# A change to a kernel

A Trainium2 kernel in raw Bass. Each change is traced through the code before it is run; then its result is given, and at the end why.

## The inputs

From the reference program:

~~~python
D_MODEL = 1024
BATCH = 1
SEQ = 256
DEPTH = 2
GRID_W = 64
CTX_LEN = 256
N_MIXERS = 2
N_A_LAYERS = (DEPTH + 1) // 2
N_B_LAYERS = DEPTH // 2
D_FF = 2816
N_MOD = 9
EPS = 1e-6
ROPE_BASE = 10000.0
Q_BLOCK = 128
NEG_INF = -1e30
A_HEADS = 8
A_HEAD_DIM = 64
A_V_DIM = 2 * A_HEAD_DIM
A_QKV_COLS = 3 * A_HEADS * A_V_DIM
A_WIDTH = A_HEADS * A_V_DIM
B_Q_HEADS = 16
B_KV_HEADS = 4
B_HEAD_DIM = 64
B_GROUP = B_Q_HEADS // B_KV_HEADS
B_QKV_COLS = (B_Q_HEADS + 2 * B_KV_HEADS) * B_HEAD_DIM
B_WIDTH = B_Q_HEADS * B_HEAD_DIM
WINDOW = 128
BAND_BLOCK = 128
DEPTH_2 = 1
N_HEADS_DIL = 6
N_HEADS_MOBA = 6
N_HEADS_MEM = 4
N_HEADS_MIX = N_HEADS_DIL + N_HEADS_MOBA + N_HEADS_MEM
HEAD_DIM = D_MODEL // N_HEADS_MIX
W_DIL = N_HEADS_DIL * HEAD_DIM
W_MOBA = N_HEADS_MOBA * HEAD_DIM
W_MEM = N_HEADS_MEM * HEAD_DIM
MIX_WIDTH = W_DIL + W_MOBA + W_MEM
IN_WIDTH = 3 * W_DIL + 3 * W_MOBA + W_MEM
DIL_CONFIGS = ((128, 1), (512, 4), (2048, 16))
MOBA_BLOCK = 256
MOBA_TOPK = 3
def setup_inputs(seed=0):
    out = dict(first_inputs(seed))
    for name, value in second_inputs(seed + 1).items():
        if name != "x":
            out[name + "_2"] = value
    return out
def setup_inputs(seed=0):
    import zlib
    import numpy as np
    out = dict(_drawn_inputs(seed))
    spreads = {}
    factors = {'a_q_gain': 2.822,
     'a_k_gain': 2.705,
     'b_q_gain': 7.103,
     'b_k_gain': 7.031,
     'b_sink': 8.0,
     'qg_dil_2': 5.651,
     'kg_dil_2': 5.344,
     'qg_moba_2': 5.583,
     'kg_moba_2': 5.316,
     'qg_mem_2': 4.609,
     'kg_mem_2': 4.853,
     'g_memtok_2': 3.481,
     'og_dil_2': 15.614,
     'og_moba_2': 15.169,
     'og_mem_2': 20.372,
     'g_ffn_2': 11.875}
    for name, (base, spread) in spreads.items():
        noise = np.random.default_rng([zlib.crc32(name.encode()), seed]).standard_normal(out[name].shape)
        drawn = base * np.exp(spread * noise) if base else spread * noise
        out[name] = jnp.asarray(drawn.astype(out[name].dtype))
    for name, factor in factors.items():
        out[name] = (out[name] * factor).astype(out[name].dtype)
    return out
~~~

## The kernel

This version passes the check below. Parts that the changes do not touch are left out, as marked.

~~~python
from contextlib import ExitStack
import concourse.bass as bass
from concourse import mybir
F32 = mybir.dt.float32
F32R = mybir.dt.float32r
F16 = mybir.dt.float16
U32 = mybir.dt.uint32
ACT = mybir.ActivationFunctionType
ALU = mybir.AluOpType
AX_X = mybir.AxisListType.X
P = 128
D = 1024
KC = D // P
NT = 256
HALVES = 2
FC = 22
WO_T = 3
R = 4
AHEAD = 3
# ... lines 20 to 27 left out
STRIP = 32
# ... lines 29 to 33 left out
BATCH_MAX = 10
SIDE_ADDS = 4 * ADA_TILES
C_AT = 2 * (BATCH_MAX - 1)
# ... lines 37 to 44 left out
EARLY_CHUNKS = ROUTE_CHUNKS + SPREAD_GROUPS
# ... lines 46 to 57 left out
def stream_plan():
    at, first = 0, {}
# ... lines 60 to 65 left out
        first[name] = at
# ... lines 67 to 78 left out
def ring_plan():
    at, first = 0, {}
# ... lines 81 to 86 left out
        first[name] = at
# ... lines 88 to 93 left out
def split_at(t):
    return t - max(0, min(t, ADA_TO) - ADA_FROM)
# ... lines 96 to 98 left out
def program(nc, w_stream, x_in, mem_in, small_in, const_in, rope_in, fan_in, mask_in, bias_in, sub_in, gelu_dram, out):
    with ExitStack() as ctx:
        def sb(name, shape, at, dt=F32):
            return nc.alloc_sbuf_tensor_at(name, shape, dt, offset=at)
        def sem(name):
            return ctx.enter_context(nc.semaphore(name))
# ... lines 105 to 107 left out
        w_hi = sb("w_hi", [P, R, D], base + 16 * KB, F32R)
        w_lo = sb("w_lo", [P, R, D], base + 32 * KB, F32R)
        X = sb("X", [P, HALVES, KC, NT], base + 48 * KB)
        H = sb("H", [P, HALVES, 2, KC, NT], base + 64 * KB, F32R)
# ... lines 112 to 115 left out
        act_hi = sb("act_hi", [P, FC, 2 * NT], arena, F32R)
        act_lo = sb("act_lo", [P, FC, 2 * NT], arena + 44 * KB, F32R)
# ... lines 118 to 144 left out
        stage_raw = sb("stage_raw", [P, 2, 512], scratch)
        stage_sq = sb("stage_sq", [P, 2, 512], scratch + 4 * KB)
        stage_rs = sb("stage_rs", [P, 2, 512], scratch + 8 * KB)
        stage_y = sb("stage_y", [P, 2, 512], scratch + 12 * KB)
# ... lines 149 to 186 left out
        bank = [ctx.enter_context(nc.psum_tensor(f"bank{n}", [P, 512], F32)) for n in range(8)]
        in_loaded = sem("in_loaded")
        x_loaded = sem("x_loaded")
        rows_ready = sem("rows_ready")
        turned = sem("turned")
        mod_stored = sem("mod_stored")
        cs_ready = sem("cs_ready")
        mod_ready = sem("mod_ready")
# ... lines 195 to 200 stand in the diff
        sq_ready = sem("sq_ready")
        x_squared = sem("x_squared")
        x_added = sem("x_added")
        x_summed = sem("x_summed")
        sq_used = sem("sq_used")
        x_sq_ready = sem("x_sq_ready")
# ... lines 207 to 223 left out
        silu_done = sem("silu_done")
# ... lines 225 to 244 left out
        def h_ap(kind, c, halves):
            return H[:, :, kind, c, :] if halves == "LC" else H[:, "LC".index(halves), kind, c, :]
# ... lines 247 to 261 left out
        for name, halves, groups, src, (scale, shift), summed in (
                ("pre0", "LC", whole, x_src("LC"), modulated(0, 0, 1), False),
                ("mix_a", "LC", whole, x_src("LC"), modulated(0, 3, 4), True),
                ("post0", "LC", whole, x_src("LC"), modulated(0, 6, 7), True),
                ("pre1", "LC", whole, x_src("LC"), modulated(1, 0, 1), True),
                ("mix_b", "LC", whole, x_src("LC"), modulated(1, 3, 4), True),
# ... lines 268 to 289 left out
        def piece_count(u, m, half=None):
# ... lines 291 to 308 left out
        def next_splits(stage, u, m):
            per = WO_T if stage[:2] == "wo" else 1
# ... lines 311 to 329 left out
        PROJ = {
# ... lines 331 to 371 left out
        STRIPS = {"wi0": bank[4], "pair_a": bank[5], "wi1": bank[4], "wi2": bank[4]}
# ... lines 373 to 385 left out
        def wi_steps(engine, f, step, unrolled=False):
            n, last = hosts(f), FC // 2
# ... lines 388 to 421 left out
        def _(sp):
            for to, src in ((small[:, :], small_in), (consts[:, :, :], const_in)):
                sp.dma_start(to, src).then_inc(in_loaded, 16)
# ... lines 425 to 429 left out
            def load_tile(stage, at, i=0):
# ... lines 431 to 434 left out
                if not isinstance(i, int):
                    if is_ada(t):
                        sp.wait_ge(tile_used, t + 1 - R + R * i)
                    else:
                        sp.wait_ge(lo_ready, split_at(t) + 1 - R + R * i)
                elif t >= R:
                    if is_ada(t - R):
                        sp.wait_ge(tile_used, t + 1 - R)
                    else:
                        sp.wait_ge(lo_ready, split_at(t - R) + 1)
# ... lines 445 to 499 left out
        def _(act):
            chain = [0]
            def link(ins):
                chain[0] += 1
                ins.then_inc(act_chain, 1)
                act.wait_ge(act_chain, chain[0])
            def split(t, i=0, per=0):
                if isinstance(i, int):
                    t, per = t + per * i, 0
# ... lines 509 to 511 left out
                act.wait_ge(raw_loaded[s], 16 * (t // R + 1) + 16 * (per // R) * i)
                if t >= R or per:
                    act.wait_ge(tile_used, t - R + 1 + per * i)
                nc.scalar.activation(w_hi[:, s, :], raw[:, s, :], ACT.Copy).then_inc(hi_ready, 1)
            def batch_out(host):
                if host[:2] == "wi":
                    act.wait_ge(part_summed, groups_before(int(host[2:]) + 1))
                else:
                    act.wait_ge(tile_used, ada_first(HOSTED[host][-1]) + ADA_TILES)
# ... lines 521 to 556 left out
            def norm(name, before={}):
# ... lines 558 to 577 left out
                if n["summed"]:
                    act.wait_ge(x_sums_ready, sums_before(n["update"]) + 1)
# ... lines 580 to 583 left out
                else:
                    at = 0
                    for g, (chunks, size) in enumerate(n["groups"]):
                        for c in chunks:
# ... lines 588 to 590 left out
                            nc.scalar.activation(cols(stage_sq[:, at % 2, :], hv), n["src"](c), ACT.Square,
# ... lines 592 to 604 left out
            def squares(update, m, halves):
                act.wait_ge(x_done, piece_count(update, m, halves[0]))
                if m >= 3:
                    act.wait_ge(acc_ready, acc_count(update, min(m - 2, added_rows(update)[-1])))
                src = X[:, :, m, :] if halves == "LC" else X[:, "LC".index(halves), m, :]
                to = squares_of(m)[:, half_cols(halves)]
                nc.scalar.activation(to.rearrange("p (a n) -> p a n", a=2) if halves == "LC" else to, src, ACT.Square,
                                     scale=D ** -0.5).then_inc(x_sq_ready, 1)
            def rows_out(update, m, tiles):
                halves, n = UPDATES[update]
# ... lines 615 to 617 left out
                squares(update, m, halves if m < KC - n else "L")
            def ffn(f, halves, update):
# ... lines 620 to 622 left out
                    act.wait_ge(mem_loaded, 16)
                    ins = nc.scalar.activation(mem_squares[:, :, :], mem[:, :, :], ACT.Square, scale=D ** -0.5)
                    ins.then_inc(mem_sq, 1)
                link(nc.scalar.activation(tiny[:, 8:9], tiny[:, 0:1], ACT.Silu))
                def chunks(i, side, done):
                    for jj in range(2):
                        t = t0 + 2 * jj
# ... lines 630 to 638 stand in the diff
                                             ).then_inc(act_hi_ready, 1)
                    if f == 0 and isinstance(i, int) and i == 0:
                        act.wait_ge(mem_sums, 1)
                        nc.scalar.activation(mem_rs[:, :], bank[6][:, 0:NT], ACT.Sqrt, bias=tiny[:, 0:1]
                                             ).then_inc(mem_root, 1)
                        link(nc.scalar.activation(tiny[:, 8:9], tiny[:, 0:1], ACT.Silu))
                wi_steps(act, f, chunks)
                root_table()
                for m in range(KC):
                    rows_out(update, m, next_splits(f"wo{f}", update, m))
            def project(stage, early=None):
# ... lines 650 to 660 left out
                for k, t in enumerate(tiles):
                    w = width(t["halves"])
                    if stage != "qkv_b" or k + AHEAD < len(tiles):
                        split(t0 + k + AHEAD)
                    if early and k == len(tiles) - 1:
                        early(0)
                    act.wait_ge(tile_used, t0 + k + 1)
# ... lines 668 to 673 left out
                    ins = nc.scalar.activation(stage_raw[:, k % 2, 0:w], proj_bank(k)[:, 0:w], ACT.Copy)
# ... lines 675 to 690 left out
            def attend_a():
                def exps(u):
                    p, q = units_a[u]
                    lo, hi = unit_keys("pair_a", q)
# ... lines 695 to 702 left out
                def copies(u):
                    p, q = units_a[u]
                    lo, hi = unit_keys("pair_a", q)
# ... lines 706 to 727 left out
                last = len(units_a)
# ... lines 729 to 750 left out
            def attention(pair):
                plan = PAIRS[pair]
                units, per = plan["units"], plan["per"]
                def exps(u):
                    p, q = units[u]
                    lo, hi = unit_keys(pair, q)
# ... lines 757 to 768 left out
                def copies(u):
                    p, q = units[u]
                    lo, hi = unit_keys(pair, q)
# ... lines 772 to 858 left out
            nc.scalar.activation(H[:, 1, 0, :, :], mem[:, :, :], ACT.Copy).then_inc(mem_split, 1)
# ... lines 860 to 882 left out
            def gelu_out(i, q, first=False, at=0):
                act.wait_ge(tile_used, t0 + at + q + 1 + R * i)
# ... lines 885 to 931 left out
            def hi_of(c, b):
                act.wait_ge(of("peer", "w_ready"), c + 1)
                nc.scalar.activation(pw_hi[:, b, :], pw[:, b, :], ACT.Copy).then_inc(of("peer", "w_hi"), 1)
# ... lines 935 to 938 left out
            def early_v(i, q, last):
                if not (last and q == R - 1):
                    act.wait_ge(tile_used, t1 + q + R * i)
# ... lines 942 to 953 left out
            for b in range(2):
                split(t2 + b + AHEAD)
                act.wait_ge(tile_used, t2 + b + 1)
                gelu_of(EARLY_CHUNKS + b, b)
                hi_of(EARLY_CHUNKS + b, b)
            def two_chunks(i):
                for b in range(2):
# ... lines 961 to 963 left out
                    act.wait_ge(tile_used, t + 1 + 4 * i)
                    gelu_of(c, b)
                    split(t + 1 + AHEAD, i, 4)
                    act.wait_ge(tile_used, t + 2 + 4 * i)
# ... lines 968 to 971 left out
            act.wait_ge(tile_used, N_RING)
# ... lines 973 to 976 left out
        def _(dve):
            chain = [0]
            def link(ins):
                chain[0] += 1
                ins.then_inc(dve_chain, 1)
                dve.wait_ge(dve_chain, chain[0])
            def split(t, i=0, per=0):
                if isinstance(i, int):
                    t, per = t + per * i, 0
# ... lines 986 to 988 left out
                dve.wait_ge(hi_ready, split_at(t) + 1 + per * i)
                nc.vector.tensor_tensor(w_lo[:, s, :], raw[:, s, :], w_hi[:, s, :].bitcast(F32), ALU.subtract
                                        ).then_inc(lo_ready, 1)
            def batch_store(host):
# ... lines 993 to 996 left out
                src = STRIPS[host][:, 0:8 * n].rearrange("p (j n v) -> p n j v", j=4, v=2)
                nc.vector.tensor_tensor(to, src, added[:, :, :, None].to_broadcast([P, n, 4, 2]), ALU.add
                                        ).then_inc(mod_stored, 1)
            def start_store(b):
                dve.wait_ge(turned, b + 1)
                to, added = modulation(0, len(ADA_ORDER))
                src = bank[6 + b][:, 0:16].rearrange("p (j n v) -> p n j v", j=4, v=2)
# ... lines 1004 to 1008 left out
            def norm(name, after={}):
# ... lines 1010 to 1012 left out
                def low(c):
# ... lines 1014 to 1027 left out
                            ins = nc.vector.scalar_tensor_tensor(out=cols(z_buf(c), hv), in0=n["src"](c),
                                                                 scalar=n["scale"](c, 0), in1=cols(rs, hv),
                                                                 op0=ALU.mult, op1=ALU.mult)
                        else:
                            ins = nc.vector.tensor_tensor(cols(z_buf(c), hv), n["src"](c), cols(rs, hv), ALU.mult)
# ... lines 1033 to 1039 left out
            def norm_by_halves(name, split_next, rest_of_update):
# ... lines 1041 to 1049 left out
                def low(step):
# ... lines 1051 to 1053 left out
                    nc.vector.tensor_tensor(H[:, half, 1, c, :], stage_y[:, c % 2, half_cols("LC"[half])],
                                            H[:, half, 0, c, :].bitcast(F32), ALU.subtract).then_inc(hl_ready, 1)
# ... lines 1056 to 1060 left out
                low(0)
                split(split_next[-1])
                z(2)
                low(1)
                rest_of_update()
                z(3)
                low(2)
                z(4)
                low(3)
                z(5)
                low(4)
                turn_rs(1)
                for step in range(6, 2 * KC):
                    z(step)
                    low(step - 1)
                low(2 * KC - 1)
            def update(m, half, src, gate):
                return nc.vector.scalar_tensor_tensor(out=X[:, half, m, :], in0=src, scalar=gate, in1=X[:, half, m, :],
                                                      op0=ALU.mult, op1=ALU.add)
            def add_squares(u, m):
                dve.wait_ge(x_sq_ready, piece_count(u, m))
                w = width(UPDATES[u][0])
                nc.vector.tensor_tensor(stage_sq[:, 0, 0:w], stage_sq[:, 0, 0:w], squares_of(m)[:, 0:w], ALU.add
                                        ).then_inc(acc_ready, 1)
            def late_rows(stage, u, half, gate, per):
                for m in range(KC - late(u), KC):
                    if half == "L":
                        dve.wait_ge(half_done, late_count(u, m))
                    else:
                        dve.wait_ge(tile_used, RING[stage] + per * (m + 1))
                    update(m, "LC".index(half), late_bank(u, m, half)[:, half_cols(half)],
                           gate(m, "LC".index(half))).then_inc(x_done, 1)
            def rows_out(stage, u, gate, per):
                halves, n = UPDATES[u]
                for m in range(KC):
                    for t in next_splits(stage, u, m)[0]:
                        split(t)
                    if m - 1 in added_rows(u):
# ... lines 1099 to 1106 stand in the diff
            def ffn(f, layer, which, halves, up):
                w = width(halves)
                t0, t1 = RING[f"wi{f}"], RING[f"wo{f}"]
                def side_tile(j, n):
                    before = groups_before(f)
                    dve.wait_ge(side_loaded[n % 2], 16 * (2 * before + n // 2 + 1) + 32 * j)
                    for k in range(2):
                        for v in range(2):
                            add = 4 * n + 2 * k + v
                            src, scale = ada_side[:, n % 2, k * 512:(k + 1) * 512], cs[:, 2 * n + k, C_AT + v:C_AT + v + 1]
                            if add >= 2:
                                dve.wait_ge(side_added, SIDE_ADDS * before + add - 1 + SIDE_ADDS * j)
                                ins = nc.vector.scalar_tensor_tensor(out=part[:, v, :], in0=src, scalar=scale,
                                                                     in1=part[:, v, :], op0=ALU.mult, op1=ALU.add)
                            else:
                                if not (isinstance(j, int) and before + j == 0):
                                    dve.wait_ge(part_summed, before + j)
                                ins = nc.vector.tensor_scalar(part[:, v, :], src, scale, None, ALU.mult)
                            ins.then_inc(side_added, 1)
                def chunks(i, side, done):
                    for jj in range(2):
# ... lines 1128 to 1144 stand in the diff
                            side_tile(side, 2 * jj + 1)
                    if f == 0 and isinstance(i, int) and i == 0:
                        dve.wait_ge(mem_root, 1)
                        link(nc.vector.reciprocal(mem_rs[:, :], mem_rs[:, :]))
                        for c in range(KC):
                            ins = nc.vector.scalar_tensor_tensor(out=mem[:, c, :], in0=mem[:, c, :],
                                                                 scalar=sm("g_mem", c), in1=mem_rs[:, :],
# ... lines 1152 to 1169 left out
            def project(stage, early=None):
# ... lines 1171 to 1178 left out
                def scaled(k):
# ... lines 1180 to 1185 left out
                    to = stage_y[:, y % 2, 0:w] if t["rope"] else dest(t)
                    nc.vector.scalar_tensor_tensor(out=to, in0=stage_raw[:, k % 2, 0:w], scalar=sm(t["gain"]), in1=rs,
                                                   op0=ALU.mult, op1=ALU.mult).then_inc(of(stage, "y_ready"), 1)
                def second(k):
# ... lines 1190 to 1196 left out
                    src = bank[4 + z % 2][:, 0:w]
# ... lines 1198 to 1259 left out
            def attend_a():
                def maxima(u):
                    p, q = units_a[u]
                    lo, hi = unit_keys("pair_a", q)
# ... lines 1264 to 1271 left out
                def weigh(u):
                    p, q = units_a[u]
                    lo, hi = unit_keys("pair_a", q)
# ... lines 1275 to 1283 left out
                def o_squares(p):
                    dve.wait_ge(of("pair_a", "o_sq"), p + 1)
                    nc.vector.tensor_reduce(o_sums[:, p, :], stage_sq[:, p % 2, :].rearrange("p (q e) -> p q e", q=4),
                                            AX_X, ALU.add).then_inc(of("pair_a", "o_summed"), 1)
# ... lines 1288 to 1301 left out
                def low(c):
# ... lines 1303 to 1309 left out
                last = len(units_a)
# ... lines 1311 to 1342 left out
            def attention(pair):
                plan = PAIRS[pair]
                units, per = plan["units"], plan["per"]
                def maxima(u):
                    p, q = units[u]
                    lo, hi = unit_keys(pair, q)
# ... lines 1349 to 1356 left out
                    for c in range(2):
                        src = bank[2 * b + c][:, 0:n]
                        head = 2 * p + c
                        if pair == "pair_b":
                            add, least = mask[:, q, :], sm("sink", head)
                        else:
                            add = bias[:, head, q, :] if head < 12 else zeros[:, 0:NT]
# ... lines 1364 to 1371 left out
                def weigh(u):
                    p, q = units[u]
                    lo, hi = unit_keys(pair, q)
# ... lines 1375 to 1385 left out
                def low(p):
# ... lines 1387 to 1417 left out
            nc.vector.tensor_reduce(strip_sum[:, :], ident.rearrange("p (n w) -> p w n", w=STRIP)[:, 0:C_AT + 2, :], AX_X,
                                    ALU.add).then_inc(cs_ready, 1)
# ... lines 1420 to 1427 left out
            def first_norm():
# ... lines 1429 to 1440 left out
                def low(c):
# ... lines 1442 to 1526 left out
            def route_low(n):
                t = RING["peer"] + AHEAD + n
                if n == 0 or n - 1 not in own_lows:
                    dve.wait_ge(lo_ready, split_at(t))
# ... lines 1531 to 1595 left out
            dve.wait_ge(lo_ready, split_at(RING["peer"] + ROUTE_CHUNKS + AHEAD))
            def onehots(i, q, first):
# ... lines 1598 to 1601 left out
                for n in range(TOKENS_PER_GROUP):
                    nc.vector.tensor_scalar(spread2[:, q % 2, n, :], iota16[:, :], idx_T[:, 1, bass.ds(tok + n, 1)], None,
                                            ALU.is_equal)
                    for part in range(2):
                        gate = idx_T[:, 2, bass.ds(tok + n, 1)] if part == 0 else gate_lo[:, bass.ds(tok + n, 1)]
# ... lines 1607 to 1617 left out
            def weight(c, b, src):
                nc.vector.tensor_tensor(pw[:, b, :], src, G[:, c, :], ALU.mult).then_inc(of("peer", "w_ready"), 1)
            def weight_low(c, b):
                dve.wait_ge(of("peer", "w_hi"), c + 1)
                nc.vector.tensor_tensor(pw_lo[:, b, :], pw[:, b, :], pw_hi[:, b, :].bitcast(F32), ALU.subtract
                                        ).then_inc(of("peer", "w_lo"), 1)
# ... lines 1624 to 1656 left out
            dve.wait_ge(tile_used, N_RING)
# ... lines 1658 to 1660 left out
            for c in range(KC):
                dve.wait_ge(of("peer", "out_turned"), c - c % 2 + 2)
                nc.vector.tensor_tensor(X[:, 0, c, :], X[:, 0, c, :],
                                        bank[4 + c // 2][:, (c % 2) * NT:(c % 2 + 1) * NT], ALU.add).then_inc(of("peer", "out_ready"), 1)
        @block.gpsimd
        def _(pool):
            def norm_by_halves(name):
                n = NORMS[name]
                for step in range(2 * KC):
                    half, c = step // KC, step % KC
                    cut = half_cols("LC"[half])
# ... lines 1672 to 1674 left out
                    nc.gpsimd.tensor_scalar(stage_y[:, c % 2, cut], z_buf(c)[:, cut], n["scale"](c, half),
                                            n["shift"](c, half), ALU.mult, ALU.add).then_inc(y_ready, 1)
            def norm(name):
                n = NORMS[name]
                for c in range(KC):
# ... lines 1680 to 1682 left out
                    for b in range(len(n["halves"])):
                        half = "LC".index(n["halves"][b])
                        cut = slice(b * NT, (b + 1) * NT)
                        ins = nc.gpsimd.tensor_scalar(stage_y[:, c % 2, cut], z_buf(c)[:, cut], n["scale"](c, half),
                                                      n["shift"](c, half), ALU.mult, ALU.add)
                    ins.then_inc(y_ready, 1)
            def project(stage):
                for t in PROJ[stage]:
# ... lines 1691 to 1696 left out
                    nc.gpsimd.tensor_tensor(stage_z[:, 1, 0:w], stage_y[:, y % 2, 0:w], rope[:, 0, 0:w], ALU.mult
                                            ).then_inc(of(stage, "cos_ready"), 1)
            def low_parts(steps):
                for n in steps:
                    t = RING["peer"] + AHEAD + n
                    if n == steps[0]:
                        pool.wait_ge(lo_ready, split_at(t))
                    pool.wait_ge(hi_ready, split_at(t) + 1)
                    nc.gpsimd.tensor_tensor(w_lo[:, t % R, :], raw[:, t % R, :], w_hi[:, t % R, :].bitcast(F32),
                                            ALU.subtract).then_inc(lo_ready, 1)
            for name in ("mix_a", "qkv_a", "post0", "pre1", "mix_b", "qkv_b", "post1"):
# ... lines 1708 to 1720 left out
            for steps in POOL_LOWS:
                low_parts(steps)
        @block.tensor
        def _(pe):
            def passes(to, s, block_at, hi, lo, first, last):
                cut = slice(block_at * P, (block_at + 1) * P)
# ... lines 1727 to 1732 stand in the diff
                    ins = passes(to[:, 0:width(halves)], t % R, k, h_ap(0, k, halves), h_ap(1, k, halves),
                                 k == 0, k == KC - 1)
                ins.then_inc(tile_used, 1)
            def strips(to, n, tile, row, first):
                for k in range(2):
                    at = STRIP * ((2 * n + k) % 4)
                    ins = nc.tensor.matmul(to[at:at + STRIP, :], cs[:, 2 * n + k, C_AT - 2 * row:C_AT - 2 * row + STRIP],
                                           tile[:, k * 512:(k + 1) * 512], start=first and n < 2, stop=n >= 2, skip_group_check=True)
# ... lines 1741 to 1756 left out
            def side_sum(f, j):
                to, first = STRIPS[f"wi{f}"], 2 * BATCH_MAX - 1
                pe.wait_ge(side_added, SIDE_ADDS * (groups_before(f) + j + 1))
                for v in range(2):
                    for half in range(2):
                        at, cut = STRIP * (2 * v + half), slice(half * NT, (half + 1) * NT)
                        ins = nc.tensor.matmul(to[at:at + STRIP, cut], row_pick[:, first - 2 * j - v:first - 2 * j - v + STRIP],
                                               part[:, v, cut], start=j == 0, stop=j == hosts(f) - 1, skip_group_check=True)
# ... lines 1765 to 1768 left out
            def ada_product(pair, g, tiles):
# ... lines 1770 to 1773 left out
                for n in tiles:
                    strips(STRIPS[pair], n, raw[:, (ada_first(g) + n) % R, :], row, row == 0).then_inc(tile_used, 1)
# ... lines 1776 to 1786 left out
            def x_sums(update, half):
                direct = range(KC - max(1, late(update)), KC)
                cut = half_cols(half)
                pe.wait_ge(acc_ready, acc_count(update, added_rows(update)[-1]))
                nc.tensor.matmul(sums_bank(half)[:, cut], ones, stage_sq[:, 0, cut], start=True, stop=False,
                                 skip_group_check=True)
                for m in direct:
                    pe.wait_ge(x_sq_ready, piece_count(update, m, half[0]))
                    ins = nc.tensor.matmul(sums_bank(half)[:, cut], ones, squares_of(m)[:, cut], start=False,
                                           stop=m == KC - 1, skip_group_check=True)
                ins.then_inc(x_sums_ready, 1)
            def first_by_halves(name, targets, t0):
                n = NORMS[name]
                for step in range(2 * KC):
                    half, k = step // KC, step % KC
                    pe.wait_ge(hl_ready, n["chunk_at"] + step + 1)
                    for at, to in enumerate(targets):
                        if step == 0:
                            pe.wait_ge(lo_ready, split_at(t0 + at) + 1)
                        ins = passes(to[:, half_cols("LC"[half])], (t0 + at) % R, k, h_ap(0, k, "LC"[half]),
                                     h_ap(1, k, "LC"[half]), k == 0, k == KC - 1)
                        if step == 2 * KC - 1:
                            ins.then_inc(tile_used, 1)
                    if step == 1:
                        x_sums(n["update"], "C")
            def first_products(name, targets, t0, halves):
                if NORMS[name]["by_halves"]:
                    first_by_halves(name, targets, t0)
                    return
                pe.wait_ge(lo_ready, split_at(t0) + len(targets))
                if name in ("post1", "ffn_c"):
                    keep_warm(bank[3], 3)
                w = width(halves)
# ... lines 1820 to 1827 stand in the diff
                t0 = RING["wi0"]
                for k in chunks:
                    pe.wait_ge(hl_ready, k + 1)
                    for n in range(AHEAD):
                        if k == 0:
                            pe.wait_ge(lo_ready, split_at(t0 + n) + 1)
                        ins = passes(bank[n][:, :], (t0 + n) % R, k, h_ap(0, k, "LC"), h_ap(1, k, "LC"), k == 0, k == KC - 1)
                        if k == KC - 1:
                            ins.then_inc(tile_used, 1)
            def ffn(f, name, halves, update):
                w = width(halves)
                t0, t1 = RING[f"wi{f}"], RING[f"wo{f}"]
                def steps(i, side, done):
                    if isinstance(i, int) and i == 0:
                        if f:
                            first_products(name, bank[0:AHEAD], t0, halves)
                        else:
                            first_chunks(range(2, KC))
                        if f == 0:
                            pe.wait_ge(mem_sq, 1)
                            for c in range(KC):
# ... lines 1849 to 1858 stand in the diff
                            batch_turn(f"wi{f}")
                wi_steps(pe, f, steps, True)
                if f == 0:
                    pe.wait_ge(mem_root, 1)
                if hosts(f):
                    pe.wait_ge(mod_stored, BATCH[f"wi{f}"] + 1)
                def row(m, half, sums_at=None):
                    cut = half_cols(half)
                    whole_row = m < KC - late(update)
                    to = bank[4 + m % 4] if whole_row else late_bank(update, m, half)
                    for kk in range(WO_T):
                        t = t1 + WO_T * m + kk
                        pe.wait_ge(lo_ready, split_at(t) + 1)
# ... lines 1872 to 1878 stand in the diff
                            ins.then_inc(tile_used, 1)
                    if not whole_row and half == "L":
                        ins.then_inc(half_done, 1)
                rows(update, row)
            def rows(update, row):
                halves, n = UPDATES[update]
                for m in range(KC - n):
                    if m >= 4:
                        pe.wait_ge(x_done, piece_count(update, m - 4))
                    row(m, halves)
                for half in "LC" if n else ():
                    for m in range(KC - n, KC):
                        pe.wait_ge(x_done, piece_count(update, m - 4 if half == "L" else 4 + m - (KC - n)))
                        row(m, half, 3 if half == "C" and m == KC - n else None)
                if not n:
                    x_sums(update, halves)
            def project(stage, name=None, early=None):
                tiles = PROJ[stage]
                t0 = RING[stage]
                if name:
                    first_products(name, [proj_bank(k) for k in range(AHEAD)], t0, tiles[0]["halves"])
                def tile_product(k):
# ... lines 1901 to 1906 left out
                    product(proj_bank(k), t0 + k, tiles[k]["halves"])
# ... lines 1908 to 1916 left out
                def rotation(k):
# ... lines 1918 to 1925 left out
                    if t["kind"] == "v":
                        for b in range(w // P):
                            ins = nc.tensor.transpose(to[:, b * P:(b + 1) * P], stage_raw[:, k % 2, b * P:(b + 1) * P],
# ... lines 1929 to 1968 left out
            def attend_a():
                last = PROJ["qkv_a"][-1]
                pe.wait_ge(of("qkv_a", "y_ready"), last["y"])
                pe.wait_ge(of("qkv_a", "z_ready"), last["z"])
                def scores(u):
                    p, q = units_a[u]
                    lo, hi = unit_keys("pair_a", q)
# ... lines 1976 to 1982 left out
                def transposes(u):
                    p, q = units_a[u]
                    lo, hi = unit_keys("pair_a", q)
# ... lines 1986 to 1992 left out
                def values(p):
# ... lines 1994 to 1997 left out
                    for q in range(4):
                        cut = slice(q * P, (q + 1) * P)
                        first = unit_keys("pair_a", q)[0] // P
# ... lines 2001 to 2004 left out
                last = len(units_a)
# ... lines 2006 to 2020 left out
            def turn_heads(heads):
                for c in heads:
# ... lines 2023 to 2025 left out
                    for q in range(4):
                        cut = slice(q * P, (q + 1) * P)
                        ins = nc.tensor.transpose(head_bank(c)[:, cut], Q[:, c, cut], ident)
                    ins.then_inc(of("pair_a", "o_turned"), 1)
            def first_heads(targets, t0):
                turn_heads(range(4))
                for k in range(KC):
                    pe.wait_ge(of("pair_a", "ol_ready"), k + 1)
                    for n, to in enumerate(targets):
                        if k == 0:
                            pe.wait_ge(lo_ready, split_at(t0 + n) + 1)
                        ins = passes(to[:, :], (t0 + n) % R, k, h_ap(0, k, "LC"), h_ap(1, k, "LC"), k == 0, k == KC - 1)
                        if k == KC - 1:
                            ins.then_inc(tile_used, 1)
                    if k + 4 < KC:
                        turn_heads(range(k + 4, k + 5))
            def attention(pair):
                plan = PAIRS[pair]
                units, per, stage = plan["units"], plan["per"], plan["proj"]
                tiles = PROJ[stage]
                q_of = Qc if pair == "pair_c" else Q
                def scores(u):
                    p, q = units[u]
                    lo, hi = unit_keys(pair, q)
# ... lines 2050 to 2067 left out
                def transposes(u):
                    p, q = units[u]
                    lo, hi = unit_keys(pair, q)
# ... lines 2071 to 2080 left out
                def values(u):
# ... lines 2082 to 2088 left out
                    cut = slice(q * P, (q + 1) * P)
# ... lines 2090 to 2099 left out
                def first(u):
# ... lines 2101 to 2116 left out
            def project_out(stage, halves, update, name=None):
# ... lines 2118 to 2122 left out
                def row(m, half, sums_at=None):
# ... lines 2124 to 2129 left out
                    pe.wait_ge(lo_ready, split_at(t0 + m) + 1)
# ... lines 2131 to 2135 left out
                    ins.then_inc(half_done if half == "L" else tile_used, 1)
# ... lines 2137 to 2155 left out
            first, steps = attention("pair_b")
# ... lines 2157 to 2162 left out
            first, steps = attention("pair_c")
# ... lines 2164 to 2182 left out
            for n in range(3):
                for t in range(2):
                    src = sel[:, n, t, :] if n < 2 else gate_tok[:, t, :]
# ... lines 2186 to 2215 left out
            def down(t, c, b, i=0, per=0, first=False):
                pe.wait_ge(lo_ready, split_at(t) + 1 + per * i)
                pe.wait_ge(of("peer", "w_lo"), c + 1)
# ... lines 2219 to 2225 left out
                ins.then_inc(tile_used, 1)
# ... lines 2227 to 2241 left out
            for c in range(KC):
                dh, cut = c // 4, slice(c * P, (c + 1) * P)
# ... lines 2244 to 2248 left out
def kernel(**inputs):
# ... lines 2250 to 2268 left out
    first = EARLY_CHUNKS
# ... lines 2270 to 2343 left out
~~~

## The check

Each version is built for the chip and then run in the instruction-level simulator with its race detector on. The run must end, and the outputs must be finite and agree with the reference within bounds. A version can fail by a data race, a semaphore race, a deadlock, NaN or inf, wrong values, a read of memory that it has not written, or a refusal by the build. The simulator fills memory that was never written with NaN and refuses most reads of bytes that still belong to an earlier tile. The race detector takes semaphore waits and drains, with what follows from them, as order. Queue order serves between TensorE's matmuls and transposes, except in the row-tile case below; on another engine it does not order a compute instruction's write after an earlier compute instruction's read, whatever the distance. It also counts as data races, when nothing orders them, two engines on one PSUM bank and 32-partition quadrant, reads included; two matmuls from different row tiles of one tiling mode into one bank and quadrant; and two Pool instructions in which different Q7 cores both read or both write the same 16 partitions, the cores being counted from each operand's start partition. A wait on an engine's compute instruction covers its earlier compute instructions. Most reads of SBUF or PSUM bytes last written under another tensor's name are refused, padding included.

## Change 1, to the kernel above

~~~diff
--- before.py
+++ after.py
@@ -195,6 +195,7 @@
         mem_split = sem("mem_split")
         raw_loaded = [sem(f"raw_loaded{s}") for s in range(R)]
         hi_ready = sem("hi_ready")
+        gate_added = sem("gate_added")
         lo_ready = sem("lo_ready")
         tile_used = sem("tile_used")
         x_done = sem("x_done")
@@ -630,9 +631,13 @@
                         if done and jj == 1:
                             batch_out(f"wi{f}")
                         split(t + AHEAD, i, 4)
-                        act.wait_ge(tile_used, t + 1 + 4 * i)
-                        nc.scalar.activation(stage_raw[:, jj, 0:w], bank[2 * jj][:, 0:w], ACT.Silu
-                                             ).then_inc(silu_done, 1)
+                        if f == 3:
+                            act.wait_ge(gate_added, 2 * i + jj + 1)
+                            src = stage_y[:, jj, NT:2 * NT]
+                        else:
+                            act.wait_ge(tile_used, t + 1 + 4 * i)
+                            src = bank[2 * jj][:, 0:w]
+                        nc.scalar.activation(stage_raw[:, jj, 0:w], src, ACT.Silu).then_inc(silu_done, 1)
                         split(t + 1 + AHEAD, i, 4)
                         act.wait_ge(a_ready, FC * f + 2 * i + jj + 1)
                         nc.scalar.activation(act_hi[:, 2 * i + jj, 0:w], stage_y[:, jj, 0:w], ACT.Copy
@@ -1099,8 +1104,12 @@
                         add_squares(u, m - 1)
                     if m < KC - n:
                         dve.wait_ge(tile_used, RING[stage] + per * (m + 1))
-                        for half in range(len(halves)):
-                            ins = update(m, half, bank[4 + m % 4][:, half * NT:(half + 1) * NT], gate(m, half))
+                        if stage == "wo3":
+                            link(update(m, 0, bank[4 + m % 4][:, 0:NT], gate(m, 0)))
+                            ins = update(m, 0, bank[4 + m % 4][:, NT:2 * NT], gate(m, 0))
+                        else:
+                            for half in range(len(halves)):
+                                ins = update(m, half, bank[4 + m % 4][:, half * NT:(half + 1) * NT], gate(m, half))
                         ins.then_inc(x_done, 1)
                 if n:
                     late_rows(stage, u, "L", gate, per)
@@ -1128,17 +1137,32 @@
                         t = t0 + 2 * jj
                         j = FC * f + 2 * i + jj
                         split(t + AHEAD, i, 4)
+                        if f == 3:
+                            dve.wait_ge(tile_used, t + 1 + 4 * i)
+                            nc.vector.tensor_reduce(stage_y[:, jj, NT:2 * NT],
+                                                    bank[2 * jj][:, :].rearrange("p (a n) -> p n a", a=2), AX_X, ALU.add
+                                                    ).then_inc(gate_added, 1)
                         split(t + 1 + AHEAD, i, 4)
                         if done and jj == 1:
                             batch_store(f"wi{f}")
-                        dve.wait_ge(silu_done, j + 1)
-                        dve.wait_ge(tile_used, t + 2 + 4 * i)
-                        nc.vector.tensor_tensor(stage_y[:, jj, 0:w], stage_raw[:, jj, 0:w], bank[2 * jj + 1][:, 0:w],
+                        if f == 3:
+                            dve.wait_ge(tile_used, t + 2 + 4 * i)
+                            link(nc.vector.tensor_reduce(stage_raw[:, jj, NT:2 * NT],
+                                                         bank[2 * jj + 1][:, :].rearrange("p (a n) -> p n a", a=2), AX_X,
+                                                         ALU.add))
+                            dve.wait_ge(silu_done, j + 1)
+                            linear = stage_raw[:, jj, NT:2 * NT]
+                        else:
+                            dve.wait_ge(silu_done, j + 1)
+                            dve.wait_ge(tile_used, t + 2 + 4 * i)
+                            linear = bank[2 * jj + 1][:, 0:w]
+                        nc.vector.tensor_tensor(stage_y[:, jj, 0:w], stage_raw[:, jj, 0:w], linear,
                                                 ALU.mult).then_inc(a_ready, 1)
                         if side is not None:
                             side_tile(side, 2 * jj)
                         dve.wait_ge(act_hi_ready, j + 1)
-                        nc.vector.tensor_tensor(act_lo[:, 2 * i + jj, 0:w], stage_y[:, jj, 0:w],
+                        low = act_hi[:, 2 * i + jj, NT:2 * NT] if f == 3 else act_lo[:, 2 * i + jj, 0:w]
+                        nc.vector.tensor_tensor(low, stage_y[:, jj, 0:w],
                                                 act_hi[:, 2 * i + jj, 0:w].bitcast(F32), ALU.subtract
                                                 ).then_inc(act_lo_ready, 1)
                         if side is not None:
@@ -1727,6 +1751,15 @@
                 nc.tensor.matmul(to, w_hi[:, s, cut], hi, start=first, stop=False, skip_group_check=True)
                 nc.tensor.matmul(to, w_hi[:, s, cut], lo, start=False, stop=False, skip_group_check=True)
                 return nc.tensor.matmul(to, w_lo[:, s, cut], hi, start=False, stop=last, skip_group_check=True)
+            def wide_passes(to, s, block_at, both, hi, first, last):
+                cut = slice(block_at * P, (block_at + 1) * P)
+                nc.tensor.matmul(to[:, :], w_hi[:, s, cut], both, start=first, stop=False, skip_group_check=True)
+                return nc.tensor.matmul(to[:, 0:NT], w_lo[:, s, cut], hi, start=False, stop=last, skip_group_check=True)
+            def wide_product(to, t, i=0, per=0):
+                pe.wait_ge(lo_ready, t + 1 + per * i)
+                for k in range(KC):
+                    ins = wide_passes(to, t % R, k, H[:, 0, :, k, :], h_ap(0, k, "L"), k == 0, k == KC - 1)
+                ins.then_inc(tile_used, 1)
             def product(to, t, halves, i=0, per=0):
                 pe.wait_ge(lo_ready, split_at(t) + 1 + per * i)
                 for k in range(KC):
@@ -1820,8 +1853,11 @@
                 for k in range(KC):
                     pe.wait_ge(hl_ready, NORMS[name]["chunk_at"] + k + 1)
                     for n, to in enumerate(targets):
-                        ins = passes(to[:, 0:w], (t0 + n) % R, k, h_ap(0, k, halves), h_ap(1, k, halves), k == 0,
-                                     k == KC - 1)
+                        if name == "post1":
+                            ins = wide_passes(to, (t0 + n) % R, k, H[:, 0, :, k, :], h_ap(0, k, "L"), k == 0, k == KC - 1)
+                        else:
+                            ins = passes(to[:, 0:w], (t0 + n) % R, k, h_ap(0, k, halves), h_ap(1, k, halves), k == 0,
+                                         k == KC - 1)
                         if k == KC - 1:
                             ins.then_inc(tile_used, 1)
             def first_chunks(chunks):
@@ -1849,10 +1885,16 @@
                                 ins = nc.tensor.matmul(bank[6][:, 0:NT], ones, mem_squares[:, c, :], start=c == 0,
                                                        stop=c == KC - 1)
                             ins.then_inc(mem_sums, 1)
-                        product(bank[AHEAD], t0 + AHEAD, halves)
+                        if f == 3:
+                            wide_product(bank[AHEAD], t0 + AHEAD)
+                        else:
+                            product(bank[AHEAD], t0 + AHEAD, halves)
                         return
                     for q in range(4):
-                        product(bank[q], t0 + q, halves, i, 4)
+                        if f == 3:
+                            wide_product(bank[q], t0 + q, i, 4)
+                        else:
+                            product(bank[q], t0 + q, halves, i, 4)
                         if q == 1 and hosts(f) and isinstance(i, int) and i <= hosts(f):
                             side_sum(f, i - 1)
                         if q == 2 and done:
@@ -1872,7 +1914,10 @@
                         pe.wait_ge(act_lo_ready, FC * f + min(FC, KC * (kk + 1)))
                         for k in range(min(KC, FC - KC * kk)):
                             j = KC * kk + k
-                            ins = passes(to[:, cut], t % R, k, act_hi[:, j, cut], act_lo[:, j, cut], j == 0, j == FC - 1)
+                            if f == 3:
+                                ins = wide_passes(to, t % R, k, act_hi[:, j, :], act_hi[:, j, 0:NT], j == 0, j == FC - 1)
+                            else:
+                                ins = passes(to[:, cut], t % R, k, act_hi[:, j, cut], act_lo[:, j, cut], j == 0, j == FC - 1)
                             if j == sums_at:
                                 x_sums(update, "L")
                         if whole_row or half == "C":
~~~

### Trace

**Step 1. The hunks.**
1. A new semaphore `gate_added`.
2. ACT `chunks`: for f == 3, waits on `gate_added` and reads `stage_y[:, jj, NT:2*NT]` instead of `bank[2*jj]`.
3. DVE `rows_out`: for `wo3`, two `update` calls on X half 0, from both halves of `bank[4 + m % 4]`, the first through `link`.
4. DVE `chunks`: for f == 3, reduces `bank[2*jj]` into `stage_y` upper columns and `bank[2*jj+1]` into `stage_raw` upper columns; the low part goes to `act_hi[..., NT:2*NT]`.
5. PE: new `wide_passes` and `wide_product`, the latter with its own wait on `lo_ready`.
6. PE `first_products`: `post1` uses `wide_passes`.
7. PE `ffn` steps: f == 3 uses `wide_product` on banks 0 to 3.
8. PE `row`: f == 3 uses `wide_passes` with `act_hi` in both roles.

**Step 2. Arithmetic and shapes of the wide passes.** Does one pass plus a half pass give the old three products? The first matmul puts `w_hi*hi` in columns 0:256 and `w_hi*lo` in 256:512; the second adds `w_lo*hi` to 0:256. Adding the halves gives all three. `H[:, 0, :, k, :]` is [P, 2, 256], the shape that `h_ap(..., "LC")` already gives for one half kind. The output is 512 fp32 columns, one bank. The first matmul starts over the whole bank and later ones accumulate, so the group is sound.

**Step 3. DVE reductions.** Does the reduction add the right pair? The view `"p (a n) -> p n a"` with a = 2 has 256 outputs, each summing columns n and n + 256. There is one PSUM input and an SBUF fp32 output, legal for VectorE. For `stage_raw[:, jj, NT:2*NT]`, `link` waits for completion before the multiply reads it, which the vector page requires because its DRAIN does not make a same-engine read safe. The upper columns of `stage_y` are written before `gate_added` rises. ACT waits for `2*i + jj + 1`: 1 and 2 on trip 0, 3 and 4 on trip 1, 21 and 22 on trip 10. DVE raises it once per jj, so the counts agree.

**Step 4. Reuse of those columns.** On the next trip DVE overwrites `stage_y[:, jj, NT:2*NT]`, which ACT read for Silu. DVE has passed `silu_done >= j + 1` for that chunk, so the read is over. The multiply's read of `stage_raw` upper columns precedes `a_ready`; ACT waits for that before `act_hi_ready`, and DVE waits for `act_hi_ready` within the same chunk. The reuse is ordered.

**Step 5. The `wo3` rows.** Two updates write the same `X[:, 0, m, :]`. The first is linked, so the second reads a finished value. `x_done` still rises once per row for this piece. The low part in `act_hi` upper columns is F32R, and PE waits on `act_lo_ready`, which DVE raises on that write.

**Step 6. The wait in `wide_product`.** The old line is `pe.wait_ge(lo_ready, split_at(t) + 1 + per * i)`. The new one is `pe.wait_ge(lo_ready, t + 1 + per * i)`. Are they equal at wi3? `split_at(t)` returns `t - max(0, min(t, ADA_TO) - ADA_FROM)`, so it removes the ring tiles between ADA_FROM and ADA_TO. Those tiles use `raw` directly: `strips(STRIPS[pair], n, raw[:, (ada_first(g) + n) % R, :], ...)` raises `tile_used` with no split. They never raise `lo_ready`.

**Step 7. How many such tiles precede wi3?** The values of ADA_FROM and ADA_TO are left out. The size of a group follows from printed lines: `SIDE_ADDS = 4 * ADA_TILES`, and `side_tile` runs n = 0..3 with adds 4n..4n+3, thus 16 per group, so ADA_TILES = 4. At least one group goes through the ring: `ada_product` reads it at ring slots, and its `STRIPS` entry is `pair_a`. That attention belongs to layer 0, ahead of `post1`, whose norm feeds wi3. The ring order itself is in left-out lines, but `STRIPS` hosts only `wi0`, `pair_a`, `wi1` and `wi2`, so wi3 hosts none. Let A be the number of these tiles; A is at least 4.

**Step 8. Can `lo_ready` run far enough ahead to satisfy the wait?** The first `wide_product` has t = t0 + 3 and needs `lo_ready >= t0 + 4`. Tiles t0 to t0 + 2 were consumed in `first_products`, whose wait still uses `split_at(t0) + len(targets)` and therefore passes; `tile_used` is t0 + 3. Splitting tile s requires ACT's wait `tile_used >= s - R + 1`, so the furthest split possible is s = t0 + 6. The count through that tile is `split_at(t0 + 6) + 1` = t0 + 7 - A, at most t0 + 3 for A = 4. The wait wants t0 + 4. Further splits need `tile_used` of t0 + 4, which is the increment of this very product.

The one escape would be A below 4, which step 7 excludes.

**Step 9. What the other engines do.** On DVE, with jj = 0, the gate reduce waits for `tile_used >= t0 + 1`, which is met; with jj = 1 the linear reduce waits for `tile_used >= t0 + 4`, which never comes. ACT stops at its own split or at `a_ready`. PE, DVE and ACT are then all held, with no other source of `lo_ready`: the Pool's `low_parts` belong to the peer ring, later and under the same slot limits. The cycle is closed.

**Step 10. Remaining places.** Is a bank overwritten while DVE reads it? With a correct wait, trip i's bank 0 would need the split of tile t0 + 4i, which DVE queues after its earlier reduce of that bank, so the increment would cover the read. The `row` code for wo3 keeps `split_at(t) + 1`. No earlier fault shows in the printed lines.

**Step 11. Weighing.** Data flow, shapes and the new semaphore hold. The wait in `wide_product` counts ring tiles rather than splits, and demands at least one split more than the four slots can supply. That happens on every schedule, at the first `wide_product` of wi3. The forecast is a deadlock; the only residual doubt is the unseen ADA constants.

Verdict before the run: it deadlocks (chance of passing: 3 in 100).

### Result

The version deadlocked.

~~~text
DeadlockException: Deadlock detected!
simulate(): machine quiescent with 40 timeline(s) still parked — deadlock:
  core 0 I-17160: parked on SemWait { wait: SyncWait { sync_type: semaphore, id: 114, ant_name: Some("lo_ready"), wait_mode: sem_ge_imm, wait_value: Some(268), wait_reg: None }, receive_overhead_ns: 29 }
  core 0 I-204
~~~

## Trying a fix

Steps 6 and 8: the parked `lo_ready` value 268 is `t + 1` in `wide_product`, likely t0 = 264; the message is cut after I-204. `split_at(t)` must return. Step 3 missed that `link` counts emitted calls, likely too few if `chunks` loops; `linear_added` counts per trip.

~~~diff
--- before.py
+++ after.py
@@ -197,4 +197,5 @@
         hi_ready = sem("hi_ready")
         gate_added = sem("gate_added")
+        linear_added = sem("linear_added")
         lo_ready = sem("lo_ready")
         tile_used = sem("tile_used")
@@ -1148,7 +1149,8 @@
                         if f == 3:
                             dve.wait_ge(tile_used, t + 2 + 4 * i)
-                            link(nc.vector.tensor_reduce(stage_raw[:, jj, NT:2 * NT],
-                                                         bank[2 * jj + 1][:, :].rearrange("p (a n) -> p n a", a=2), AX_X,
-                                                         ALU.add))
+                            nc.vector.tensor_reduce(stage_raw[:, jj, NT:2 * NT],
+                                                    bank[2 * jj + 1][:, :].rearrange("p (a n) -> p n a", a=2), AX_X,
+                                                    ALU.add).then_inc(linear_added, 1)
+                            dve.wait_ge(linear_added, 2 * i + jj + 1)
                             dve.wait_ge(silu_done, j + 1)
                             linear = stage_raw[:, jj, NT:2 * NT]
@@ -1757,5 +1759,5 @@
                 return nc.tensor.matmul(to[:, 0:NT], w_lo[:, s, cut], hi, start=False, stop=last, skip_group_check=True)
             def wide_product(to, t, i=0, per=0):
-                pe.wait_ge(lo_ready, t + 1 + per * i)
+                pe.wait_ge(lo_ready, split_at(t) + 1 + per * i)
                 for k in range(KC):
                     ins = wide_passes(to, t % R, k, H[:, 0, :, k, :], h_ap(0, k, "L"), k == 0, k == KC - 1)
~~~

With `split_at(t)`, PE waits only for the split of its own tile, which the four slots can supply, and bank reuse follows the DVE reduces. `linear_added` reaches 2 * i + jj + 1 at each reduce, on every trip, and no longer disturbs `dve_chain`. The new semaphore costs one of the 256 on the core, of which some are reserved. What remains is left-out code around wi3 and wo3, such as the aliasing of the upper columns; a pass is likely. Chance of passing: 85 in 100.

The patched version passed the check.

The pass confirms that `split_at(t)` in `wide_product` ends the deadlock and cures the fault; the patched version was not run on a chip. The `linear_added` hunk was not tested alone, so it is not proven; it rests on a guess, marked likely, that the DVE loop is rolled. It replaces one needed wait by another, and the patch gives up no part of the change. No other printed wait needs mending.

## Why change 1 failed

A wait must count what its semaphore counts. `lo_ready` rises once per split tile, and `strips` feeds the ada tiles to the PE from `raw`, raising `tile_used` alone. Before the change `product` protected these lines with `split_at(t) + 1 + per * i`.

The wait can never be met, which the Trainium skill's page on debugging hangs lists as a usual cause, so a chip would hang too (not run).

The trace in hindsight. The forecast was right, and steps 6 to 8 decided it.

Step 3 is likely false in "`link` waits for completion before the multiply reads it". `chain[0]` is a Python count fixed when the body is traced. The `isinstance(i, int)` tests, and `unrolled`, which is False by default and which the PE passes as True, suggest that the DVE loop is rolled (the DVE's call is not printed). Then later trips wait for a value already met, and the reduce's result can be read unordered.

Step 5's "The first is linked, so the second reads a finished value" likely fails for the same reason, the real count having passed the Python one. Step 11's claim that the data flow holds would then fail too. All three rest on `wi_steps`, whose loop is left out, and no run had the `split_at` repair without the `linear_added` hunk. In the patched version the wait for `2 * i + jj + 1` follows the trip, and the `link` in `rows_out` keeps a true count. That hunk does not bear on the deadlock, since a wait that is already met holds no engine.

Step 7 had to infer the ada tiles' place in the ring, since the constants are left out; the runs agree with it.

To carry over. When a new helper copies a wait on a semaphore that some ring tiles never raise, check that it keeps the converting index such as `split_at`, and compare the wanted count with the most that the ring slots can supply before the waiter itself runs.
